# A change to a kernel

A Trainium2 kernel in raw Bass. Each change is traced through the code before it is run; then its result is given, and at the end why.

## The inputs

From the reference program:

~~~python
D_MODEL = 1024
BATCH = 1
SEQ = 256
DEPTH = 1
HEAD_DIM = 64
N_HEADS_FOX = 8
N_HEADS_MOBA = 8
FOX_WIDTH = N_HEADS_FOX * HEAD_DIM
MOBA_WIDTH = N_HEADS_MOBA * HEAD_DIM
MIX_WIDTH = FOX_WIDTH + MOBA_WIDTH
IN_WIDTH = 3 * FOX_WIDTH + 3 * MOBA_WIDTH + N_HEADS_FOX
Q_BLOCK = 128
MOBA_BLOCK = 256
MOBA_TOPK = 3
MOBA_Q_CHUNK = 64
NUM_BUCKETS = 32
MAX_DISTANCE = 128
N_EXPERTS = 32
TOP_K = 4
D_EXPERT = D_MODEL
SWIGLU_LIMIT = 7.0
SWIGLU_ALPHA = 1.702
EXPERT_ROW_BLOCK = 128
RMS_EPS = 1e-6
D_FF = 2816
F_GROUPS = 4
F_GROUP_CH = 128
F_WIDTH = F_GROUPS * F_GROUP_CH
DA_HEADS = 4
DA_HEAD_DIM = 64
DA_V_DIM = 2 * DA_HEAD_DIM
QK_WIDTH = DA_HEADS * 2 * DA_HEAD_DIM
V_WIDTH = DA_HEADS * DA_V_DIM
GATE_WIDTH = 2 * D_MODEL
IN_WIDTH_2 = F_WIDTH + 2 * QK_WIDTH + V_WIDTH + GATE_WIDTH
REL_BUCKETS = 32
REL_MAX_DIST = 128
NORM_EPS = 1e-6
SUBLN_EPS = 1e-5
_drawn_inputs = setup_inputs
def setup_inputs(seed=0):
    out = dict(first_inputs(seed))
    for name, value in second_inputs(seed + 1).items():
        if name != "x":
            out[name + "_2"] = value
    return out
def setup_inputs(seed=0):
    import zlib
    import numpy as np
    out = dict(_drawn_inputs(seed))
    spreads = {}
    factors = {'g_post_ffn': 3.39,
     'b_router': 2.841,
     'b_gate_up': 8.0,
     'b_down': 8.0,
     'ffn1_norm_2': 6.884,
     'mix_norm_2': 4.402,
     'lambda_q2_2': 37.52,
     'lambda_k2_2': 200.0,
     'subln_g_2': 179.325,
     'ffn2_norm_2': 29.562,
     'final_norm_2': 22.516,
     'rel_bias_2': 7.101,
     'lambda_k1_2': 4.118}
    for name, (base, spread) in spreads.items():
        noise = np.random.default_rng([zlib.crc32(name.encode()), seed]).standard_normal(out[name].shape)
        drawn = base * np.exp(spread * noise) if base else spread * noise
        out[name] = jnp.asarray(drawn.astype(out[name].dtype))
    for name, factor in factors.items():
        out[name] = (out[name] * factor).astype(out[name].dtype)
    return out
~~~

## The kernel

This version passes the check below. Parts that the changes do not touch are left out, as marked.

~~~python
import math
from contextlib import ExitStack
import concourse.bass as bass
import numpy as np
from concourse import mybir
F32 = mybir.dt.float32
I32 = mybir.dt.int32
U32 = mybir.dt.uint32
ALU = mybir.AluOpType
ACT = mybir.ActivationFunctionType
AX = mybir.AxisListType.X
P = 128
T = 256
TT = T // P
D = 1024
KT = D // P
HALF = 512
DH = 64
# ... lines 19 to 26 stand in the diff
LAMBDA_INIT = 0.8 - 0.6 * math.exp(-0.3 * 0)
SLOTS = 4
SLAB = KT * D
# ... lines 30 to 32 left out
C_ID, C_FLIP, C_MASK, C_TRI, C_OH, C_IOTA, C_END = 0, 128, 256, 384, 896, 1152, 1280
R_C, R_GPM, R_GPF, R_F1, R_MN, R_F2, R_ADA, R_SUB, R_END = 0, 8, 16, 24, 32, 40, 48, 96, 97
def tables():
# ... lines 36 to 40 left out
    t = np.arange(T)
    for tt in range(TT):
# ... lines 43 to 49 stand in the diff
        f[:, st * 2 * T:st * 2 * T + T] = np.cos(a)
        f[:, st * 2 * T + T:(st + 1) * 2 * T] = np.sin(a)
# ... lines 52 to 55 left out
def two_blocks(nc, a, const1, const2, out):
    with ExitStack() as ctx:
        def sb(name, cols, parts=P, dt=F32):
            return ctx.enter_context(nc.sbuf_tensor(name, [parts, cols], dt))
        sems = {}
        def sem(name):
            if name not in sems:
                sems[name] = ctx.enter_context(nc.semaphore(name))
            return sems[name]
        PS = ctx.enter_context(nc.psum_tensor("PS", [P, 8, HALF], F32))
        ring = sb("ring", SLOTS * SLAB)
        X = sb("X", TT * D)[:, :].rearrange("p (t d) -> p t d", t=TT)
        XNf = sb("XN", TT * D)
        XN = XNf[:, :].rearrange("p (t d) -> p t d", t=TT)
        HTf = sb("HT", KT * T)
        HT = HTf[:, :].rearrange("p (k t) -> p k t", k=KT)
        ARENA_COLS = 13270
        arena = sb("arena", ARENA_COLS)
        K1 = sb("ident", P)
        IOTA = sb("iota", P)
        ONES = sb("ones", P)
        VALS = sb("vals", 32 * 4)
        VC = sb("veccols", 104)
        AB = sb("adacols", 32)
        ST = sb("stats", 96)
        COND = sb("cond", 8)
        CNT = ctx.enter_context(nc.sbuf_tensor("counts", [1, NE + 2], I32))
        toeplitz_dram = nc.dram_tensor("toeplitz_rows", (8, 384), F32, kind="Internal").ap()
        def area(off, *shape, parts=P):
            n = int(np.prod(shape))
            assert off + n <= ARENA_COLS
            v = arena[0:parts, off:off + n]
            if len(shape) == 2:
                v = v.rearrange("p (a b) -> p a b", a=shape[0])
            elif len(shape) == 3:
                v = v.rearrange("p (a b c) -> p a b c", a=shape[0], b=shape[1])
            return v
        ident = K1[:, :]
        ones = ONES[:, :]
# ... lines 95 to 103 left out
        TRI = area(11776, TT, T)
# ... lines 105 to 111 left out
        GB = HTf[0:64, D:2 * D].rearrange("p (a b) -> p a b", a=2)
        OH = area(4096, T, parts=NE)
        RB1 = area(4352, 8, parts=NE)
        VROWS = area(4480, P, parts=R_END)
# ... lines 116 to 140 stand in the diff
        REL = area(1300, TT, T)
        RTMP = area(0, TT, T)
        GS = area(4096, KT, T)
# ... lines 144 to 147 left out
        CS = area(11264, TT, 2 * T)
        CC = area(12288, 2, P)
# ... lines 150 to 157 left out
        LAMR = area(12800, 4, DH, parts=1)
        MG = area(3072, HALF)
        def slab_view(g):
            s = g % SLOTS
            return ring[:, s * SLAB:(s + 1) * SLAB].rearrange("p (k n) -> p k n", k=KT)
        ADA, WIN, WOUT, MOE0 = [0, 1, 5, 6, 7, 8], [2, 3, 4], 9, 10
        FF1 = MOE0 + 3 * NE
# ... lines 165 to 187 left out
        def unit(kind, slab, n0, eng, op, dst, tt=0, gate_tile=None, gate=0, guard=0):
# ... lines 189 to 208 left out
        def ffn_units(base):
            used = [0] * KT
            for j in range(3):
                n = min(KT, FT - j * KT)
                gates = [unit("T", base + 2 * j, t * P, "A", "silu", GS[:, t, :], guard=used[t]) for t in range(n)]
# ... lines 214 to 228 left out
        release = {}
        for n, g in enumerate(ADA):
            release[g] = (sem("ada_rows_mm"), n + 1)
        for u in units:
            release[u["slab"]] = (sem("unit_mm"), u["i"] + 1)
        release[WOUT] = (sem("wo_mm"), 1)
        for b, base in enumerate((FF1, FF2)):
            for j in range(3):
                release[base + 6 + j] = (sem("down_mm"), 3 * b + j + 1)
        release[WFA] = release[WFA + 1] = (sem("branches_mm"), KT)
# ... lines 239 to 266 stand in the diff
            def expert_source(m, e):
                if m % 3 == 2:
                    return a["w_down"][0, bass.ds(e, 1)].rearrange("o (k p) n -> p (o k) n", p=P)
                w = a["w_gate_up"][0, bass.ds(e, 1)].rearrange("o (k p) n -> p (o k) n", p=P)
                return w[:, :, (m % 3) * D:(m % 3 + 1) * D]
            def load(g):
# ... lines 273 to 295 stand in the diff
            sp.wait_ge(sem("stored"), 16)
        @block.gpsimd
        def _(pool):
            def load(dst, src, s):
                with nc.allow_non_contiguous_dma(reason="a few small vectors"):
# ... lines 301 to 308 stand in the diff
                 bass.AP(tensor=a["rel_bias_2"].tensor, offset=a["rel_bias_2"].offset, ap=[[0, P], [P, 1], [1, P]]),
                 "vals_in")
# ... lines 311 to 315 left out
            for n, (part, g) in enumerate(((2, "g_post_mix"), (5, "g_post_ffn"))):
# ... lines 317 to 320 left out
                    pool.wait_ge(sem("ada_row"), 3)
                for h in range(2):
# ... lines 323 to 338 stand in the diff
                ins.then_inc(sem("pool_step"), 1)
                pool.wait_ge(sem("pool_step"), step[0])
            pool.wait_ge(sem("pos_parts"), 1)
# ... lines 342 to 348 left out
            link(pool.tensor_scalar(BK, REL, 0.0, 16.0, ALU.is_gt, ALU.mult))
            link(pool.tensor_scalar(RTMP, BK, 0.125, -1.0, ALU.mult, ALU.add))
            link(pool.tensor_tensor(REL, REL, RTMP, ALU.mult))
            for step_at in TWO_SIDED:
# ... lines 353 to 363 stand in the diff
        @block.scalar
# ... lines 365 to 379 stand in the diff
                for u in units[u0:u1]:
                    if u["eng"] != "A":
                        continue
                    src = PS[:, u["i"] % 4, 0:(T if u["kind"] == "T" else HALF)]
# ... lines 384 to 391 left out
            def norm(k, version, scale, bias):
                if version:
                    act.wait_ge(sem("x_ver"), version)
                else:
                    act.wait_ge(sem("x_in"), 16)
                for tt in range(TT):
                    f(XN[:, tt, :], X[:, tt, :], ACT.Square, accum_out=ST[:, tt:tt + 1]).then_inc(sem("norm_ssq"), 1)
# ... lines 399 to 402 left out
                for n, kt in enumerate((2, 3, 6, 7)):
                    act.wait_ge(sem("norm_turned"), KT // 2 * k + kt // 2 + 1)
                    src = PS[:, kt // 2, (kt % 2) * T:(kt % 2 + 1) * T]
# ... lines 406 to 442 left out
            act.wait_ge(sem("wo_mm"), 1)
            post_norm(0)
            norm(1, 1, AB[:, 24:32], AB[:, 16:24])
            for tt in range(TT):
                act.wait_ge(sem("router_max"), tt + 1)
                f(RT[:, tt, 16:20], RT[:, tt, 0:4], ACT.Exp, bias=RT[:, tt, 24:25],
                  accum_out=RT[:, tt, 25:26]).then_inc(sem("router_exp"), 1)
# ... lines 450 to 464 stand in the diff
                    n = act.value_load(CNT[0:1, bass.ds(e, 1)], min_val=0, max_val=T)
                    def gate(c):
                        act.wait_ge(sem("gate_min"), done(e, c))
                        act.wait_ge(sem("gated"), before(e, c))
# ... lines 469 to 488 stand in the diff
            norm(3, 3, VC[:, R_MN:R_MN + 8], None)
            copy_units(m2[0], m3[0])
# ... lines 491 to 495 left out
            for t in range(8 + 1):
                if t < 8:
# ... lines 498 to 504 left out
                    for c in range(2):
                        ins = f((PA, PB)[b][:, c, :], PS[:, 2 * b + c, 0:T], ACT.Exp,
                                bias=ST[:, 28 + 2 * b + c:29 + 2 * b + c],
# ... lines 508 to 527 left out
        def _(pe):
            mm = nc.tensor.matmul
# ... lines 530 to 554 left out
            def by_token(lhs, g, nk, first, last, s):
                w = slab_view(g)
                for tt in range(TT):
                    for h in range(2):
                        for k in range(nk):
                            ins = mm(PS[:, 4 + 2 * tt + h, :], lhs[:, k, tt * P:(tt + 1) * P],
                                     w[:, k, h * HALF:(h + 1) * HALF], start=first and k == 0, stop=last and k == nk - 1,
                                     skip_group_check=True)
# ... lines 563 to 583 left out
            def ada_spread(part, h):
# ... lines 585 to 587 left out
                else:
                    pe.wait_ge(sem("gg_half"), 1 if part == 2 else 3)
# ... lines 590 to 596 stand in the diff
            pe.wait_ge(sem("cond"), 1)
            pe.wait_ge(sem("ones"), 1)
# ... lines 599 to 609 left out
            for tt in range(TT):
                for k in range(KT):
                    mm(PS[:, 7, tt * 8:tt * 8 + 8], HT[:, k, tt * P:(tt + 1) * P], WF[:, k, :], start=k == 0, stop=False)
# ... lines 613 to 618 stand in the diff
            pe.wait_ge(sem("cum"), 1)
            pe.wait_ge(sem("unit_A"), m1[1])
# ... lines 621 to 625 left out
            for t in range(NHEAD + 2):
                if t < NHEAD:
# ... lines 628 to 633 left out
                    for qt in range(TT):
                        keys = P * (qt + 1)
                        bank = PS[:, b, P * qt:P * qt + keys]
# ... lines 637 to 666 left out
            slab_wait(pe, WOUT)
            by_token(MIXT, WOUT, KT, True, True, sem("wo_mm"))
            norm(1)
            pe.wait_ge(sem("router_in"), 32)
# ... lines 671 to 685 left out
            mm(PS[0:1, 5, 2 * NE:3 * NE], ones[:, 0:1], MK[:, 1, :], start=False, stop=True).then_inc(sem("rank_mm"), 1)
# ... lines 687 to 691 left out
            pe.wait_ge(sem("bdn_in"), 16)
            for tt in range(TT):
                for h in range(2):
                    ins = mm(PS[:, 4 + 2 * tt + h, :], GTT[:, tt * P:(tt + 1) * P], BDN[:, h * HALF:(h + 1) * HALF],
                             start=True, stop=False, skip_group_check=True)
            ins.then_inc(sem("bias_out_mm"), 1)
            for s in ("xt_mm", "gate_mm", "up_mm", "hidt_mm", "sgt_mm", "expert_down_mm", "combined"):
                pe.sem_inc(sem(s), 1)
# ... lines 700 to 781 stand in the diff
                    last = units[u1 - 1]["ordinal"] - (FT - KT * j - nk)
                    pe.wait_ge(sem("unit_D"), last)
                    slab_wait(pe, base + 6 + j)
                    by_token(HID[:, KT * j:KT * j + nk, :], base + 6 + j, nk, j == 0, j == 2, sem("down_mm"))
# ... lines 786 to 790 left out
            pe.wait_ge(sem("four_in"), 32)
# ... lines 792 to 810 left out
            mm(PS[:, 7, 0:1], ones[0:1, :], ST[0:1, 79:80], start=True, stop=True).then_inc(sem("lam_mm"), 1)
            for t in range(8 + 2):
                if t < 8:
# ... lines 814 to 816 left out
                    for c in range(2):
                        bank = PS[:, 2 * b + c, 0:T]
# ... lines 819 to 860 left out
            by_token(MT, WOUT2, KT, True, True, sem("wo_mm"))
# ... lines 862 to 865 left out
        def _(dve):
# ... lines 867 to 872 left out
            def stt(out_, in0, scalar, in1, op0, op1):
                return v.scalar_tensor_tensor(out=out_, in0=in0, scalar=scalar, in1=in1, op0=op0, op1=op1)
# ... lines 875 to 881 left out
                        ins = v.tensor_scalar(u["dst"], src, DH ** -0.5, None, ALU.mult)
                    elif u["op"] == "mul":
                        dve.wait_ge(sem("unit_A"), u["gate"])
                        ins = v.tensor_tensor(u["dst"], src, u["gate_tile"], ALU.mult)
                    else:
                        ins = v.tensor_copy(u["dst"], src)
# ... lines 888 to 925 left out
                ins.then_inc(sem("x_ver"), 1)
# ... lines 927 to 931 left out
                ins.then_inc(sem("x_ver"), 1)
# ... lines 933 to 960 left out
            v.memset(ones, 1.0).then_inc(sem("ones"), 1)
# ... lines 962 to 977 left out
            v.tensor_scalar(FEX[:, 2, :], FEX[:, 2, :], 1.0, None, ALU.add).then_inc(sem("forget_one"), 1)
# ... lines 979 to 1009 left out
                    v.tensor_copy(MIXT[o:o + DH, h // 2, :], PS[o:o + DH, 4 + h % 2, 0:T]).then_inc(sem("att_out"), 1)
# ... lines 1011 to 1016 stand in the diff
                link(v.max(r[:, 0:8], LG[:, tt, :]))
                v.tensor_scalar(r[:, 24:25], r[:, 0:1], -1.0, None, ALU.mult).then_inc(sem("router_max"), 1)
                link(v.max_index(IXU[:, tt, :], r[:, 0:8], LG[:, tt, :]))
                link(v.tensor_copy(r[:, 8:16], IXU[:, tt, :]))
# ... lines 1021 to 1034 left out
            v.memset(POS, -1000.0).then_inc(sem("chosen"), 1)
            for h in range(2):
                dve.wait_ge(sem("htok_mm"), 1 + h)
                v.tensor_copy(XN[:, 0, h * HALF:(h + 1) * HALF], PS[:, h, :]).then_inc(sem("htok_D"), 1)
            dve.wait_ge(sem("rank_mm"), 1)
            rank = PS[:, 5, 0:2 * NE].rearrange("p (t e) -> p t e", t=TT)
# ... lines 1041 to 1048 stand in the diff
            dve.wait_ge(sem("pos_in"), 32)
            v.tensor_scalar(POS_HI, POS_RAW, 16, None, ALU.arith_shift_right)
# ... lines 1051 to 1119 stand in the diff
            copy_units(m1[0], m2[0])
            dve.wait_ge(sem("down_mm"), 3)
            add_result(0.5)
            norm(3, VC[:, R_MN:R_MN + 8], None)
            copy_units(m2[0], m3[0])
            dve.wait_ge(sem("lam_in"), 64)
# ... lines 1126 to 1131 left out
            v.tensor_scalar(ST[0:1, 79:80], ST[0:1, 78:79], -1.0, -LAMBDA_INIT, ALU.mult, ALU.add).then_inc(sem("lam_row"), 1)
# ... lines 1133 to 1139 left out
            for t in range(8 + 1):
# ... lines 1141 to 1146 left out
                if t >= 1:
# ... lines 1148 to 1152 left out
                    stt(pr[:, 0, :], pr[:, 0, :], r[:, 0:1], pr[:, 1, :], ALU.mult, ALU.add).then_inc(sem("diff_norm"), 1)
# ... lines 1154 to 1171 left out
            dve.wait_ge(sem("wo_mm"), 2)
# ... lines 1173 to 1175 left out
            dve.wait_ge(sem("down_mm"), 6)
# ... lines 1177 to 1198 left out
~~~

## The check

Each version is built for the chip and then run in the instruction-level simulator with its race detector on. The run must end, and the outputs must be finite and agree with the reference within bounds. A version can fail by a data race, a semaphore race, a deadlock, NaN or inf, wrong values, a read of memory that it has not written, or a refusal by the build. The simulator fills memory that was never written with NaN and refuses most reads of bytes that still belong to an earlier tile.

## Change 1, to the kernel above

~~~diff
--- before.py
+++ after.py
@@ -19,8 +19,12 @@
 NHEAD = 16
 NE = 32
 TOPK = 4
-CH = 64
+CH = 32
 NCH = T // CH
+QUARTERS = P // CH
+QC = D // QUARTERS
+GR = P
+NGR = T // GR
 DFF = 2816
 FT = DFF // P
 NEG = -1.0e30
@@ -43,7 +47,7 @@
         k[:, C_TRI + tt * T:C_TRI + (tt + 1) * T] = (tt * P + i)[:, None] <= t[None, :]
     bucket = np.searchsorted(CAUSAL_BUCKETS, T - 1 - t, side="right")
     k[:NE, C_OH:C_OH + T] = np.arange(NE)[:, None] == bucket[None, :]
-    k[:, C_IOTA:C_IOTA + P] = i % CH
+    k[:, C_IOTA:C_IOTA + P] = i
     f = np.zeros((P, 5 * T), np.float32)
     for st in range(TT):
         a = 2 * np.pi * ((st * P + i)[:, None] * t[None, :] % T) / T
@@ -116,25 +120,27 @@
         BK = area(12752, TT, T)
         FEX = area(10240, 3, 16)
         MIXT = XNf[:, :].rearrange("p (k t) -> p k t", k=KT)
-        BGU = area(3072, 2 * D)
-        GA = [area(5120 + 512 * c, HALF) for c in range(NCH)]
-        HIDT = [area(7168 + 512 * c, 4, P) for c in range(NCH)]
-        XTE = [HTf[:, 512 * c:512 * (c + 1)].rearrange("p (k j) -> p k j", k=KT) for c in range(NCH)]
-        SEL = [area(9216 + 128 * c, TT, CH) for c in range(NCH)]
-        GC, SIG, UC, YSB = (area(9728 + 512 * j, HALF) for j in range(4))
-        SG = area(11776, TT, P)
-        SGT = area(12032, T)
-        ESEL = [area(12288, CH), area(12352, CH)]
-        POS = area(12416, NCH, TT, 33)
-        GT = area(12680, TT, 33)
+        YS = area(3072, NGR, D)
+        GA = [area(5120 + QC * c, QC) for c in range(NCH)]
+        HIDT = [area(5120 + QC * c, 2, P) for c in range(NCH)]
+        BGU = area(7168, 2 * D)
+        XTE = [HTf[:, 1024 * g:1024 * (g + 1)].rearrange("p (k j) -> p k j", k=KT) for g in range(NGR)]
+        SEL = [area(9216 + 256 * g, TT, GR) for g in range(NGR)]
+        GC, SIG, UC = (area(9728 + QC * j, QC) for j in range(3))
+        SG = [area(10496 + 256 * g, TT, GR) for g in range(NGR)]
+        SGT = [area(11008 + 256 * g, T) for g in range(NGR)]
+        POS = area(11520, NGR, TT, 33)
+        GT = area(11652, TT, 33)
+        BKM = area(11776, TT * T)
+        ESEL = [area(12288 + CH * j, CH) for j in range(2)]
         WR = area(5120, KT, NE)
         BRR = area(5376, NE, parts=1)
-        BDN = area(7168, D, parts=NE)
-        GTT = area(8192, T, parts=NE)
-        LG = area(8448, TT, NE)
-        MK = area(8512, TT, NE)
-        RT = area(8576, TT, 64)
-        IXU = area(8704, TT, 8).bitcast(U32)
+        BDN = area(4096, D, parts=NE)
+        GTT = area(5440, T, parts=NE)
+        LG = area(5696, TT, NE)
+        MK = area(5760, TT, NE)
+        RT = area(5824, TT, 64)
+        IXU = area(5952, TT, 8).bitcast(U32)
         NP = T + TT
         POS_RAW, POS_HI, POS_LO = (arena[:, 260 * j:260 * j + NP].bitcast(I32) for j in range(3))
         POS_HF, POS_LF = (arena[:, 780 + 260 * j:780 + 260 * j + NP] for j in range(2))
@@ -239,28 +245,39 @@
         release[WOUT2] = (sem("wo_mm"), 2)
         expert_mm = [sem("gate_mm"), sem("up_mm"), sem("expert_down_mm")]
         slot_full = [sem(f"slot{s}_full") for s in range(SLOTS)]
-        def done(e, c):
+        def done(e, c=NCH - 1):
             return NCH * e + c + 2
-        def before(e, c):
+        def before(e, c=0):
             return NCH * e + c + 1
+        def g_done(e, g=NGR - 1):
+            return NGR * e + g + 2
+        def g_before(e, g=0):
+            return NGR * e + g + 1
         def slab_wait(eng, g):
             eng.wait_ge(slot_full[g % SLOTS], 16 * (g // SLOTS + 1))
         def moe_slab_wait(eng, i, j):
             g = MOE0 + j
             eng.wait_ge(slot_full[g % SLOTS], (3 * i + g // SLOTS + 1) * 16)
-        def chunks(eng, count, e, body, counted):
+        def steps(eng, count, body, counted, n, size, value):
             body(0)
             def level(c):
-                if c == NCH:
+                if c == n:
                     return
-                with eng.If(count > CH * c):
+                with eng.If(count > size * c):
                     body(c)
                     level(c + 1)
                 with eng.Else():
                     for s in counted:
-                        eng.wait_ge(s, done(e, c - 1))
-                        eng.sem_inc(s, NCH - c)
+                        eng.wait_ge(s, value(c - 1))
+                        eng.sem_inc(s, n - c)
             level(1)
+        def chunks(eng, count, e, body, counted):
+            steps(eng, count, body, counted, NCH, CH, lambda c: done(e, c))
+        def groups(eng, count, e, body, counted):
+            steps(eng, count, body, counted, NGR, GR, lambda g: g_done(e, g))
+        def result_tile(c, t):
+            r = CH * (c % (GR // CH))
+            return YS[r:r + CH, c // (GR // CH), QC * t:QC * (t + 1)]
         block = ctx.enter_context(nc.Block())
         @block.sync
         def _(sp):
@@ -273,23 +290,50 @@
                 if g >= SLOTS:
                     if MOE0 <= g - SLOTS < FF1:
                         m = g - SLOTS - MOE0
-                        sp.wait_ge(expert_mm[m % 3], done(m // 3, NCH - 1))
+                        sp.wait_ge(expert_mm[m % 3], done(m // 3))
                     else:
                         sp.wait_ge(*release[g - SLOTS])
                 m = g - MOE0
                 src = expert_source(m, m // 3) if MOE0 <= g < FF1 else sources[g]
                 dst = slab_view(g)[:, 0:src.shape[1], 0:src.shape[2]]
                 sp.dma_start(dst, src).then_inc(slot_full[g % SLOTS], 16)
-            for g in range(MOE0 + SLOTS):
-                load(g)
+            def small(dst, src, s):
+                sp.dma_start(dst, src).then_inc(sem(s), 16)
+            with nc.allow_non_contiguous_dma(reason="a few small vectors"):
+                small(VROWS[R_C:R_C + 8], a["c"].rearrange("o (k p) -> (o k) p", p=P), "vec_in")
+                for r, n in ((R_GPM, "g_pre_mix"), (R_GPF, "g_pre_ffn"), (R_F1, "ffn1_norm_2"), (R_MN, "mix_norm_2"),
+                             (R_F2, "ffn2_norm_2"), (R_ADA, "b_ada"), (R_SUB, "subln_g_2")):
+                    v = a[n].rearrange("o (k p) -> (o k) p", p=P)
+                    small(VROWS[r:r + v.shape[0]], v, "vec_in")
+                small(K1[:, :], const1[:, C_ID:C_ID + P], "k_in")
+                small(X, a["x"][0].rearrange("(t p) d -> p t d", p=P), "x_in")
+                small(OH, const1[0:NE, C_OH:C_OH + T], "oh_in")
+                small(RB1, a["rel_bias"], "oh_in")
+                for g in range(WOUT + SLOTS):
+                    load(g)
+                sp.wait_ge(*release[WOUT])
+                small(WR, a["w_router"][0].rearrange("(k p) n -> p k n", p=P), "router_in")
+                small(BRR, a["b_router"], "router_in")
+                small(BDN, a["b_down"][0], "bdn_in")
+                small(BGU[0:NE], a["b_gate_up"][0], "bgu_in")
+                pos = a["positions_2"]
+                small(POS_RAW[:, 0:T], bass.AP(tensor=pos.tensor, offset=pos.offset, ap=[[0, P], [1, T]]), "pos_in")
+                small(POS_RAW[:, T:NP], pos.rearrange("o (t p) -> p (o t)", p=P), "pos_in")
+            load(WOUT + SLOTS)
             with sp.Fori(0, NE // 4 - 1) as i:
                 for j in range(12):
-                    sp.wait_ge(expert_mm[j % 3], i * (4 * NCH) + done(j // 3, NCH - 1))
+                    sp.wait_ge(expert_mm[j % 3], i * (4 * NCH) + done(j // 3))
                     g = MOE0 + SLOTS + j
                     m = SLOTS + j
                     e = i * 4 + m // 3
                     sp.dma_start(slab_view(g), expert_source(m, e)).then_inc(slot_full[g % SLOTS], 16)
             for g in range(MOE0 + 3 * NE - 8, N_SLABS):
+                if g == FF1 + 8 + SLOTS:
+                    sp.wait_ge(*release[g - SLOTS])
+                    sp.dma_start(CS, const2[:, 0:4 * T].rearrange("p (t n) -> p t n", t=TT)).then_inc(sem("four_in"), 16)
+                    sp.dma_start(CC, const2[:, 4 * T:5 * T].rearrange("p (a b) -> p a b", a=2)).then_inc(sem("four_in"), 16)
+                    for j, n in enumerate(("lambda_q1_2", "lambda_k1_2", "lambda_q2_2", "lambda_k2_2")):
+                        sp.dma_start(LAMR[:, j, :], a[n]).then_inc(sem("lam_in"), 16)
                 load(g)
             sp.wait_ge(sem("result_ready"), 2)
             sp.dma_start(out[0].rearrange("(t p) d -> p t d", p=P), XN).then_inc(sem("stored"), 16)
@@ -301,8 +345,6 @@
                     pool.dma_start(dst, src).then_inc(sem(s), 16)
             load(MASK, const1[:, C_MASK:C_MASK + P], "mask_in")
             load(FLIP, const1[:, C_FLIP:C_FLIP + P], "mask_in")
-            load(OH, const1[0:NE, C_OH:C_OH + T], "oh_in")
-            load(RB1, a["rel_bias"], "oh_in")
             load(WF, a["w_in"][0][:, 3 * D:3 * D + 8].rearrange("(k p) n -> p k n", p=P), "wf_in")
             load(BROW, a["b_forget"], "wf_in")
             load(VALS[:, :].rearrange("p (o n) -> p o n", o=1),
@@ -323,16 +365,9 @@
                     load(GB[32 * h:32 * h + 1, 0, :], a["b_ada"][:, part * D + h * HALF:part * D + (h + 1) * HALF], "gb_in")
                     load(GB[32 * h:32 * h + 1, 1, :], a[g][:, h * HALF:(h + 1) * HALF], "gb_in")
             pool.wait_ge(sem("wo_mm"), 1)
-            load(WR, a["w_router"][0].rearrange("(k p) n -> p k n", p=P), "router_in")
-            load(BRR, a["b_router"], "router_in")
-            load(BDN, a["b_down"][0], "bdn_in")
-            pool.wait_ge(sem("x_ver"), 1)
-            pool.memset(BGU, 0.0).then_inc(sem("bgu_zero"), 1)
-            pool.wait_ge(sem("bgu_zero"), 1)
-            load(BGU[0:NE], a["b_gate_up"][0], "bgu_in")
-            pos = a["positions_2"]
-            load(POS_RAW[:, 0:T], bass.AP(tensor=pos.tensor, offset=pos.offset, ap=[[0, P], [1, T]]), "pos_in")
-            load(POS_RAW[:, T:NP], pos.rearrange("o (t p) -> p (o t)", p=P), "pos_in")
+            for r in (NE, 2 * NE):
+                pool.memset(BGU[r:2 * r], 0.0).then_inc(sem("bgu_zero"), 1)
+            pool.wait_ge(sem("bgu_zero"), 2)
             step = [0]
             def link(ins):
                 step[0] += 1
@@ -353,11 +388,6 @@
                 link(pool.tensor_scalar(RTMP, REL, float(step_at), None, ALU.is_ge))
                 link(pool.tensor_tensor(BK, BK, RTMP, ALU.add))
             pool.memset(BIAS2, 0.0).then_inc(sem("buckets_ready"), 1)
-            pool.wait_ge(sem("down_mm"), 3)
-            load(CS, const2[:, 0:4 * T].rearrange("p (t n) -> p t n", t=TT), "four_in")
-            load(CC, const2[:, 4 * T:5 * T].rearrange("p (a b) -> p a b", a=2), "four_in")
-            for j, n in enumerate(("lambda_q1_2", "lambda_k1_2", "lambda_q2_2", "lambda_k2_2")):
-                load(LAMR[:, j, :], a[n], "lam_in")
             pool.wait_ge(sem("x_ver"), 4)
             load(FNR, bass.AP(tensor=a["final_norm_2"].tensor, offset=a["final_norm_2"].offset, ap=[[0, P], [1, D]]),
                  "fnr_in")
@@ -365,15 +395,8 @@
         def _(act):
             def load(dst, src, s):
                 act.dma_start(dst, src).then_inc(sem(s), 16)
-            load(X, a["x"][0].rearrange("(t p) d -> p t d", p=P), "x_in")
-            load(VROWS[R_C:R_C + 8], a["c"].rearrange("o (k p) -> (o k) p", p=P), "vec_in")
-            for r, n in ((R_GPM, "g_pre_mix"), (R_GPF, "g_pre_ffn"), (R_F1, "ffn1_norm_2"), (R_MN, "mix_norm_2"),
-                         (R_F2, "ffn2_norm_2"), (R_ADA, "b_ada"), (R_SUB, "subln_g_2")):
-                v = a[n].rearrange("o (k p) -> (o k) p", p=P)
-                load(VROWS[r:r + v.shape[0]], v, "vec_in")
-            load(K1[:, :], const1[:, C_ID:C_ID + P], "k_in")
-            load(IOTA[:, :], const1[:, C_IOTA:C_IOTA + P], "k_in")
-            load(TRI, const1[:, C_TRI:C_TRI + 2 * T].rearrange("p (t n) -> p t n", t=TT), "k_in")
+            load(IOTA[:, :], const1[:, C_IOTA:C_IOTA + P], "tri_in")
+            load(TRI, const1[:, C_TRI:C_TRI + 2 * T].rearrange("p (t n) -> p t n", t=TT), "tri_in")
             def f(out_, in_, func=ACT.Copy, **kw):
                 return nc.scalar.activation(out_, in_, func, **kw)
             def copy_units(u0, u1):
@@ -450,15 +473,16 @@
             for h in range(2):
                 act.wait_ge(sem("htok_mm"), 3 + h)
                 f(XN[:, 1, h * HALF:(h + 1) * HALF], PS[:, 2 + h, :]).then_inc(sem("htok_A"), 1)
-            for s in ("sig", "xt_sb", "hidt_sb", "sgt_sb"):
+            for s in ("sig", "xt_sb", "hidt_sb", "sgt_sb", "y_A"):
                 act.sem_inc(sem(s), 1)
             act.wait_ge(sem("routed"), 1)
-            def gathered(e, n):
-                def body(c):
-                    act.wait_ge(sem("xt_mm"), done(e, c))
-                    f(XTE[c], PS[:, 2, :].rearrange("p (k j) -> p k j", k=KT)).then_inc(sem("xt_sb"), 1)
-                chunks(act, n, e, body, [sem("xt_sb")])
-            gathered(0, act.value_load(CNT[0:1, 0:1], min_val=0, max_val=T))
+            def gathered(e):
+                def body(g):
+                    act.wait_ge(sem("xt_mm"), g_done(e, g))
+                    f(XTE[g], PS[:, 0:2, :].rearrange("p b (k j) -> p (b k) j", k=KT // 2)).then_inc(sem("xt_sb"), 1)
+                return body
+            n0 = act.value_load(CNT[0:1, 0:1], min_val=0, max_val=T)
+            groups(act, n0, 0, gathered(0), [sem("xt_sb")])
             with act.Fori(0, NE // 4) as i:
                 for q in range(4):
                     e = i * 4 + q
@@ -469,20 +493,25 @@
                         f(SIG, GC, ACT.Sigmoid, scale=1.702).then_inc(sem("sig"), 1)
                     chunks(act, n, e, gate, [sem("sig")])
                     nn = act.value_load(CNT[0:1, bass.ds(e + 1, 1)], min_val=0, max_val=T)
-                    def next_x(c):
-                        act.wait_ge(sem("xt_mm"), done(e + 1, c))
-                        act.wait_ge(sem("up_mm"), done(e, c))
-                        f(XTE[c], PS[:, 2, :].rearrange("p (k j) -> p k j", k=KT)).then_inc(sem("xt_sb"), 1)
-                    chunks(act, nn, e + 1, next_x, [sem("xt_sb")])
+                    act.wait_ge(sem("up_mm"), done(e))
+                    groups(act, nn, e + 1, gathered(e + 1), [sem("xt_sb")])
+                    act.wait_ge(sem("combined"), g_before(e))
+                    def selections(g):
+                        act.wait_ge(sem("sgt_mm"), g_done(e, g))
+                        f(SGT[g], PS[:, 3, 0:T]).then_inc(sem("sgt_sb"), 1)
+                    groups(act, n, e, selections, [sem("sgt_sb")])
                     def turn(c):
                         act.wait_ge(sem("hidt_mm"), done(e, c))
-                        act.wait_ge(sem("expert_down_mm"), before(e, c))
-                        f(HIDT[c], PS[:, 3, :].rearrange("p (k j) -> p k j", k=4)).then_inc(sem("hidt_sb"), 1)
-                        act.wait_ge(sem("sgt_mm"), done(e, c))
-                        act.wait_ge(sem("combined"), before(e, c))
-                        f(SGT, PS[:, 0, 0:T]).then_inc(sem("sgt_sb"), 1)
-                    chunks(act, n, e, turn, [sem("hidt_sb"), sem("sgt_sb")])
-            act.wait_ge(sem("combined"), done(NE - 1, NCH - 1))
+                        f(HIDT[c], PS[:, 2 + c % 2, 0:2 * P].rearrange("p (k j) -> p k j", k=2)).then_inc(sem("hidt_sb"), 1)
+                    chunks(act, n, e, turn, [sem("hidt_sb")])
+                    def result(c):
+                        act.wait_ge(sem("expert_down_mm"), done(e, c))
+                        for t in (2, 3):
+                            ins = f(result_tile(c, t), PS[CH * t:CH * (t + 1), c % 2, 0:QC])
+                        ins.then_inc(sem("y_A"), 1)
+                    act.wait_ge(sem("y_zero"), 1)
+                    chunks(act, n, e, result, [sem("y_A")])
+            act.wait_ge(sem("combined"), g_done(NE - 1))
             post_norm(1)
             norm(2, 2, VC[:, R_F1:R_F1 + 8], None)
             copy_units(m1[0], m2[0])
@@ -590,7 +619,7 @@
                 mm(PS[:, 7, :], ones[0:1, :], MR[1][:, h * HALF:(h + 1) * HALF], start=True,
                    stop=True).then_inc(sem("spread_mm"), 1)
             pe.wait_ge(sem("vec_in"), 16 * 8)
-            pe.wait_ge(sem("k_in"), 16 * 3)
+            pe.wait_ge(sem("k_in"), 16)
             nc.tensor.transpose(PS[:, 7, 0:R_END], VROWS, ident[0:R_END, 0:R_END]).then_inc(sem("vec_mm"), 1)
             pe.wait_ge(sem("oh_in"), 32)
             mm(PS[0:8, 5, 0:T], RB1, OH, start=True, stop=True).then_inc(sem("trow_mm"), 1)
@@ -613,6 +642,7 @@
                 ins = mm(PS[:, 7, tt * 8:tt * 8 + 8], ones[0:1, :], BROW, start=False, stop=True)
             ins.then_inc(sem("f_mm"), 1)
             pe.wait_ge(sem("forget_log"), 1)
+            pe.wait_ge(sem("tri_in"), 32)
             for tt in range(TT):
                 ins = mm(PS[0:8, 7, 0:T], FEX[:, 1, tt * 8:tt * 8 + 8], TRI[:, tt, :], start=tt == 0, stop=tt == 1)
             ins.then_inc(sem("cum_mm"), 1)
@@ -700,82 +730,99 @@
             pe.wait_ge(sem("htok_A"), 2)
             pe.wait_ge(sem("htok_D"), 2)
             def gather(e):
-                def body(c):
-                    pe.wait_ge(sem("sel"), done(e, c))
-                    pe.wait_ge(sem("xt_sb"), before(e, c))
+                def body(g):
+                    pe.wait_ge(sem("sel"), g_done(e, g))
+                    if g:
+                        pe.wait_ge(sem("xt_sb"), g_done(e, g - 1))
                     for k in range(KT):
                         for tt in range(TT):
-                            ins = mm(PS[:, 2, k * CH:(k + 1) * CH], XN[:, tt, k * P:(k + 1) * P], SEL[c][:, tt, :],
-                                     start=tt == 0, stop=tt == 1)
+                            ins = mm(PS[:, k // 4, (k % 4) * GR:(k % 4 + 1) * GR], XN[:, tt, k * P:(k + 1) * P],
+                                     SEL[g][:, tt, :], start=tt == 0, stop=tt == 1)
                     ins.then_inc(sem("xt_mm"), 1)
                 return body
-            def hidden(bank, col0, c, w, par):
-                for h in range(2):
-                    mm(PS[64 * h:64 * h + CH, bank, :], ESEL[par], BGU[:, col0 + h * HALF:col0 + (h + 1) * HALF],
-                       start=True, stop=False)
+            def quarters(bank, lhs, w, bias=None):
+                if bias is not None:
+                    col0, selector = bias
+                    for t in range(QUARTERS):
+                        mm(PS[CH * t:CH * (t + 1), bank, 0:QC], selector, BGU[:, col0 + t * QC:col0 + (t + 1) * QC],
+                           start=True, stop=False)
                 for k in range(KT):
-                    for h in range(2):
-                        ins = mm(PS[64 * h:64 * h + CH, bank, :], XTE[c][:, k, :], w[:, k, h * HALF:(h + 1) * HALF],
-                                 start=False, stop=k == KT - 1)
+                    for t in range(QUARTERS):
+                        ins = mm(PS[CH * t:CH * (t + 1), bank, 0:QC], lhs(k), w[:, k, t * QC:(t + 1) * QC],
+                                 start=bias is None and k == 0, stop=k == KT - 1)
                 return ins
+            def slots(c):
+                o = CH * (c % (GR // CH))
+                return lambda k: XTE[c // (GR // CH)][:, k, o:o + CH]
             pe.wait_ge(sem("bgu_in"), 16)
+            pe.wait_ge(sem("bgu_zero"), 2)
             n0 = pe.value_load(CNT[0:1, 0:1], min_val=0, max_val=T)
-            chunks(pe, n0, 0, gather(0), [sem("xt_mm")])
+            groups(pe, n0, 0, gather(0), [sem("xt_mm")])
             with pe.Fori(0, NE // 4) as i:
                 for q in range(4):
                     e = i * 4 + q
                     n = pe.value_load(CNT[0:1, bass.ds(e, 1)], min_val=0, max_val=T)
                     moe_slab_wait(pe, i, 3 * q)
                     pe.wait_ge(sem("esel"), e + 1)
+                    pe.wait_ge(sem("y_D"), before(e))
+                    pe.wait_ge(sem("y_A"), before(e))
+                    pe.wait_ge(sem("xt_sb"), g_done(e))
                     def gate(c):
-                        pe.wait_ge(sem("xt_sb"), done(e, c))
-                        pe.wait_ge(sem("gate_min"), before(e, c))
-                        if c == 0:
-                            pe.wait_ge(sem("sgt_sb"), before(e, 0))
-                        hidden(0, 0, c, slab_view(MOE0 + 3 * q), q % 2).then_inc(sem("gate_mm"), 1)
+                        if c >= 2:
+                            pe.wait_ge(sem("gate_min"), done(e, c - 2))
+                        quarters(c % 2, slots(c), slab_view(MOE0 + 3 * q), (0, ESEL[q % 2])).then_inc(sem("gate_mm"), 1)
                     chunks(pe, n, e, gate, [sem("gate_mm")])
                     moe_slab_wait(pe, i, 3 * q + 1)
+                    pe.wait_ge(sem("hidt_sb"), before(e))
+                    pe.wait_ge(sem("sgt_sb"), g_before(e))
                     def up(c):
-                        pe.wait_ge(sem("up_clip"), before(e, c))
-                        if c == 0:
-                            pe.wait_ge(sem("y_sb"), before(e, 0))
-                        hidden(1, D, c, slab_view(MOE0 + 3 * q + 1), q % 2).then_inc(sem("up_mm"), 1)
+                        if c >= 2:
+                            pe.wait_ge(sem("up_clip"), done(e, c - 2))
+                        quarters(2 + c % 2, slots(c), slab_view(MOE0 + 3 * q + 1), (D, ESEL[q % 2])).then_inc(sem("up_mm"), 1)
                     chunks(pe, n, e, up, [sem("up_mm")])
                     nn = pe.value_load(CNT[0:1, bass.ds(e + 1, 1)], min_val=0, max_val=T)
-                    chunks(pe, nn, e + 1, gather(e + 1), [sem("xt_mm")])
+                    pe.wait_ge(sem("gate_min"), done(e))
+                    groups(pe, nn, e + 1, gather(e + 1), [sem("xt_mm")])
+                    pe.wait_ge(sem("up_clip"), done(e))
+                    def selections(g):
+                        pe.wait_ge(sem("sel_gates"), g_done(e, g))
+                        if g:
+                            pe.wait_ge(sem("sgt_sb"), g_done(e, g - 1))
+                        for tt in range(TT):
+                            ins = nc.tensor.transpose(PS[:, 3, tt * P:(tt + 1) * P], SG[g][:, tt, :], ident)
+                        ins.then_inc(sem("sgt_mm"), 1)
+                    groups(pe, n, e, selections, [sem("sgt_mm")])
+                    def turn(c):
+                        pe.wait_ge(sem("hid"), done(e, c))
+                        if c == 1:
+                            pe.wait_ge(sem("sgt_sb"), g_done(e))
+                        if c >= 2:
+                            pe.wait_ge(sem("hidt_sb"), done(e, c - 2))
+                        for j in range(2):
+                            ins = nc.tensor.transpose(PS[:, 2 + c % 2, j * P:(j + 1) * P], GA[c][:, j * P:(j + 1) * P], ident)
+                        ins.then_inc(sem("hidt_mm"), 1)
+                    chunks(pe, n, e, turn, [sem("hidt_mm")])
+                    moe_slab_wait(pe, i, 3 * q + 2)
+                    pe.wait_ge(sem("xt_sb"), g_done(e + 1))
                     def down(c):
-                        pe.wait_ge(sem("hid"), done(e, c))
-                        pe.wait_ge(sem("hidt_sb"), before(e, c))
-                        for j in range(4):
-                            ins = nc.tensor.transpose(PS[:, 3, j * P:(j + 1) * P], GA[c][:, j * P:(j + 1) * P], ident)
-                        ins.then_inc(sem("hidt_mm"), 1)
-                        pe.wait_ge(sem("sel_gates"), done(e, c))
-                        if c == 0:
-                            pe.wait_ge(sem("gate_min"), done(e, NCH - 1))
-                        pe.wait_ge(sem("sgt_sb"), before(e, c))
-                        for tt in range(TT):
-                            ins = nc.tensor.transpose(PS[:, 0, tt * P:(tt + 1) * P], SG[:, tt, :], ident)
-                        ins.then_inc(sem("sgt_mm"), 1)
-                        if c == 0:
-                            moe_slab_wait(pe, i, 3 * q + 2)
-                            pe.wait_ge(sem("up_clip"), done(e, NCH - 1))
                         pe.wait_ge(sem("hidt_sb"), done(e, c))
-                        pe.wait_ge(sem("y_sb"), before(e, c))
-                        w = slab_view(MOE0 + 3 * q + 2)
-                        for k in range(KT):
-                            lhs = HIDT[c][:, k % 4, (k // 4) * CH:(k // 4 + 1) * CH]
-                            for h in range(2):
-                                ins = mm(PS[64 * h:64 * h + CH, 1, :], lhs, w[:, k, h * HALF:(h + 1) * HALF],
-                                         start=k == 0, stop=k == KT - 1)
-                        ins.then_inc(sem("expert_down_mm"), 1)
-                        pe.wait_ge(sem("y_sb"), done(e, c))
-                        pe.wait_ge(sem("sgt_sb"), done(e, c))
+                        if c >= 2:
+                            pe.wait_ge(sem("y_D"), done(e, c - 2))
+                            pe.wait_ge(sem("y_A"), done(e, c - 2))
+                        quarters(c % 2, lambda k: HIDT[c][:, k % 2, (k // 2) * CH:(k // 2 + 1) * CH],
+                                 slab_view(MOE0 + 3 * q + 2)).then_inc(sem("expert_down_mm"), 1)
+                    chunks(pe, n, e, down, [sem("expert_down_mm")])
+                    def combine(g):
+                        last = GR // CH * (g + 1) - 1
+                        pe.wait_ge(sem("sgt_sb"), g_done(e, g))
+                        pe.wait_ge(sem("y_D"), done(e, last))
+                        pe.wait_ge(sem("y_A"), done(e, last))
                         for tt in range(TT):
                             for h in range(2):
-                                ins = mm(PS[:, 4 + 2 * tt + h, :], SGT[64 * h:64 * h + CH, tt * P:(tt + 1) * P],
-                                         YSB[64 * h:64 * h + CH, :], start=False, stop=False, skip_group_check=True)
+                                ins = mm(PS[:, 4 + 2 * tt + h, :], SGT[g][:, tt * P:(tt + 1) * P],
+                                         YS[:, g, h * HALF:(h + 1) * HALF], start=False, stop=False, skip_group_check=True)
                         ins.then_inc(sem("combined"), 1)
-                    chunks(pe, n, e, down, [sem("hidt_mm"), sem("sgt_mm"), sem("expert_down_mm"), sem("combined")])
+                    groups(pe, n, e, combine, [sem("combined")])
             def down_products(b, base, u1):
                 for j in range(3):
                     nk = min(KT, FT - KT * j)
@@ -1011,6 +1058,7 @@
             post_norm(0, GGM)
             norm(1, AB[:, 24:32], AB[:, 16:24])
             dve.wait_ge(sem("router_mm"), 1)
+            dve.wait_ge(sem("tri_in"), 32)
             link(v.tensor_copy(LG, PS[:, 4, 0:2 * NE].rearrange("p (t e) -> p t e", t=TT)))
             for tt in range(TT):
                 r = RT[:, tt, :]
@@ -1041,8 +1089,8 @@
             dve.wait_ge(sem("chosen"), 1)
             link(stt(POS[:, 0, :, 0:NE], rank, 999.0, MK, ALU.add, ALU.mult))
             link(v.tensor_scalar(POS[:, 0, :, 0:NE], POS[:, 0, :, 0:NE], -1000.0, None, ALU.add))
-            for c in range(1, NCH):
-                v.tensor_scalar(POS[:, c, :, 0:NE], POS[:, 0, :, 0:NE], -float(CH * c), None, ALU.add)
+            for g in range(1, NGR):
+                v.tensor_scalar(POS[:, g, :, 0:NE], POS[:, 0, :, 0:NE], -float(GR * g), None, ALU.add)
             v.tensor_copy(CNT[0:1, 0:NE], PS[0:1, 5, 2 * NE:3 * NE]).then_inc(sem("routed"), 1)
             dve.wait_ge(sem("gates_mm"), 1)
             v.tensor_copy(GTT, PS[0:NE, 6, 0:T]).then_inc(sem("gates_sb"), 1)
@@ -1051,69 +1099,72 @@
             link(v.tensor_scalar(POS_LO, POS_RAW, 65535, None, ALU.bitwise_and))
             v.tensor_copy(POS_HF, POS_HI)
             v.tensor_copy(POS_LF, POS_LO).then_inc(sem("pos_parts"), 1)
-            for s in ("sel", "gate_min", "gated", "up_clip", "hid", "sel_gates", "y_sb", "bias2"):
+            for s in ("sel", "gate_min", "gated", "up_clip", "hid", "sel_gates", "y_D", "bias2"):
                 dve.sem_inc(sem(s), 1)
             dve.wait_ge(sem("routed"), 1)
             def select(e):
-                def body(c):
+                def body(g):
                     for tt in range(TT):
-                        ins = v.tensor_scalar(SEL[c][:, tt, :], IOTA[:, 0:CH], POS[:, c, tt, bass.ds(e, 1)], None,
+                        ins = v.tensor_scalar(SEL[g][:, tt, :], IOTA[:, 0:GR], POS[:, g, tt, bass.ds(e, 1)], None,
                                               ALU.is_equal)
                     ins.then_inc(sem("sel"), 1)
                 return body
             n0 = dve.value_load(CNT[0:1, 0:1], min_val=0, max_val=T)
-            chunks(dve, n0, 0, select(0), [sem("sel")])
+            groups(dve, n0, 0, select(0), [sem("sel")])
             v.tensor_scalar(ESEL[0], ones[:, 0:CH], ident[:, 0:1], None, ALU.mult).then_inc(sem("esel"), 1)
+            dve.wait_ge(sem("bias_out_mm"), 1)
+            v.memset(YS, 0.0).then_inc(sem("y_zero"), 1)
+            dve.wait_ge(sem("y_zero"), 1)
             dve.wait_ge(sem("buckets_ready"), 1)
             with dve.Fori(0, NE // 4) as i:
                 for q in range(4):
                     e = i * 4 + q
                     n = dve.value_load(CNT[0:1, bass.ds(e, 1)], min_val=0, max_val=T)
+                    dve.wait_ge(sem("expert_down_mm"), before(e))
                     def gate(c):
                         dve.wait_ge(sem("gate_mm"), done(e, c))
                         dve.wait_ge(sem("sig"), before(e, c))
                         dve.wait_ge(sem("gated"), before(e, c))
-                        if c == 0:
-                            dve.wait_ge(sem("bias2"), e * 2 + 1)
-                        v.tensor_scalar(GC, PS[:, 0, :], 7.0, None, ALU.min).then_inc(sem("gate_min"), 1)
+                        v.tensor_scalar(GC, PS[:, c % 2, 0:QC], 7.0, None, ALU.min).then_inc(sem("gate_min"), 1)
                         dve.wait_ge(sem("sig"), done(e, c))
                         dve.wait_ge(sem("gate_min"), done(e, c))
-                        if c == 0:
-                            dve.wait_ge(sem("hidt_mm"), before(e, 0))
                         v.tensor_tensor(GA[c], GC, SIG, ALU.mult).then_inc(sem("gated"), 1)
                     chunks(dve, n, e, gate, [sem("gate_min"), sem("gated")])
-                    dve.wait_ge(sem("up_mm"), before(e, 0))
-                    v.tensor_scalar(ESEL[(q + 1) % 2], ones[:, 0:CH], ident[:, bass.ds(e + 1, 1)], None, ALU.mult).then_inc(sem("esel"), 1)
-                    dve.wait_ge(sem("xt_mm"), done(e, NCH - 1))
+                    dve.wait_ge(sem("up_mm"), before(e))
+                    v.tensor_scalar(ESEL[(q + 1) % 2], ones[:, 0:CH], ident[:, bass.ds(e + 1, 1)], None,
+                                    ALU.mult).then_inc(sem("esel"), 1)
+                    dve.wait_ge(sem("xt_mm"), g_done(e))
                     nn = dve.value_load(CNT[0:1, bass.ds(e + 1, 1)], min_val=0, max_val=T)
-                    chunks(dve, nn, e + 1, select(e + 1), [sem("sel")])
+                    groups(dve, nn, e + 1, select(e + 1), [sem("sel")])
+                    def gates(g):
+                        for tt in range(TT):
+                            ins = v.tensor_scalar(SG[g][:, tt, :], IOTA[:, 0:GR], POS[:, g, tt, bass.ds(e, 1)],
+                                                  GT[:, tt, bass.ds(e, 1)], ALU.is_equal, ALU.mult)
+                        ins.then_inc(sem("sel_gates"), 1)
+                    dve.wait_ge(sem("sgt_mm"), g_before(e))
+                    groups(dve, n, e, gates, [sem("sel_gates")])
                     def up(c):
                         dve.wait_ge(sem("up_mm"), done(e, c))
                         dve.wait_ge(sem("hid"), before(e, c))
-                        v.tensor_scalar(UC, PS[:, 1, :], 7.0, -7.0, ALU.min, ALU.max).then_inc(sem("up_clip"), 1)
+                        v.tensor_scalar(UC, PS[:, 2 + c % 2, 0:QC], 7.0, -7.0, ALU.min, ALU.max).then_inc(sem("up_clip"), 1)
                         dve.wait_ge(sem("up_clip"), done(e, c))
                         dve.wait_ge(sem("gated"), done(e, c))
                         stt(GA[c], UC, 1.0, GA[c], ALU.add, ALU.mult).then_inc(sem("hid"), 1)
                     chunks(dve, n, e, up, [sem("up_clip"), sem("hid")])
+                    dve.wait_ge(sem("combined"), g_before(e))
                     def result(c):
-                        dve.wait_ge(sem("sgt_mm"), before(e, c))
-                        for tt in range(TT):
-                            for d in range(2):
-                                ins = v.tensor_scalar(SG[:, tt, d * CH:(d + 1) * CH], IOTA[:, 0:CH],
-                                                      POS[:, c, tt, bass.ds(e, 1)], GT[:, tt, bass.ds(e, 1)],
-                                                      ALU.is_equal, ALU.mult)
-                        ins.then_inc(sem("sel_gates"), 1)
                         dve.wait_ge(sem("expert_down_mm"), done(e, c))
-                        dve.wait_ge(sem("combined"), before(e, c))
-                        v.tensor_copy(YSB, PS[:, 1, :]).then_inc(sem("y_sb"), 1)
-                    chunks(dve, n, e, result, [sem("sel_gates"), sem("y_sb")])
+                        for t in (0, 1):
+                            ins = v.tensor_copy(result_tile(c, t), PS[CH * t:CH * (t + 1), c % 2, 0:QC])
+                        ins.then_inc(sem("y_D"), 1)
+                    chunks(dve, n, e, result, [sem("y_D")])
                     dve.wait_ge(sem("bias2"), e * 2 + 1)
-                    v.tensor_scalar(GC, BK.rearrange("p a b -> p (a b)"), IOTA[:, bass.ds(e, 1)], None,
+                    v.tensor_scalar(BKM, BK.rearrange("p a b -> p (a b)"), IOTA[:, bass.ds(e, 1)], None,
                                     ALU.is_equal).then_inc(sem("bias2"), 1)
                     dve.wait_ge(sem("bias2"), e * 2 + 2)
                     for h in range(4):
                         acc = BIAS2[:, h, :, :].rearrange("p a b -> p (a b)")
-                        ins = stt(acc, GC, VALS[:, bass.ds(e * 4 + h, 1)], acc, ALU.mult, ALU.add)
+                        ins = stt(acc, BKM, VALS[:, bass.ds(e * 4 + h, 1)], acc, ALU.mult, ALU.add)
                     ins.then_inc(sem("bias2"), 1)
             post_norm(1, GGF)
             norm(2, VC[:, R_F1:R_F1 + 8], None)
~~~

### Trace

1. The diff, in order.
   - Constants: CH 64→32, so NCH=8; QUARTERS=4, QC=256, GR=128, NGR=2.
   - Table: C_IOTA holds `i` instead of `i % CH`.
   - Arena: YS, GA/HIDT, BGU, SEL, SG, SGT, POS, GT, BKM, ESEL, BDN, GTT, LG, MK, RT and IXU move or appear.
   - Helpers: `done`/`before` per chunk, `g_done`/`g_before` per group, `steps`, `result_tile`.
   - Loads: most small ones move to sync; `tri_in` is split from `k_in`.
   - Pool: memsets BGU rows 32..127 only.
   - Scalar, tensor and vector expert loops: rewritten over PSUM banks 0 to 3, with y_A, y_D and y_zero.

2. Arena overlaps. YS is 3072..5120, GA[c] is 5120+256c up to 7168, BGU 7168..9216, SEL 9216..9728, GC/SIG/UC 9728..10496, SG 10496..11008, SGT 11008..11520. POS is 2·2·33=132 columns, 11520..11652; GT ends at 11718; BKM is 11776..12288; ESEL ends at 12352; BK starts at 12752. Among the live overlaps are YS on BDN, GA on WR/BRR/GTT/LG/MK/RT/IXU, HIDT on GA, and BKM on TRI.

3. Does the YS memset destroy BDN? `dve.wait_ge(sem("bias_out_mm"), 1)` precedes `v.memset(YS, 0.0)`, and the BDN product raises that semaphore. GTT is read by the same product. The first GA write comes later on the same vector queue. TRI is read by the rank products, whose result the vector engine waits for before it writes BKM.

4. Does the early load into 4096..5120, 7168..9216 or 0..258 hit a live tile? BDN, BGU and positions now wait only for `wo_mm` 1, where BGU and positions formerly also followed `x_ver` 1. Attention results are consumed by then. The addresses of GGM, GGF and any post_norm scratch are left out, so an overlap with GGM is neither shown nor excluded.

5. Startup loads. `vec_in` gets 1+7=8 transfers, `oh_in` 2, `k_in` 1, matching `16 * 8`, 32 and 16. IOTA and TRI raise `tri_in` to 32; the tensor engine waits before `cum_mm`, and the vector engine before routing. Any left-out `k_in` wait is unseen. Sync loads slabs 0..12, waits `wo_mm` 1, issues the router loads, then slab 13. Slabs 10..12 need releases of 6..8, all ada rows, so nothing there waits on the router. The final constants wait `release[FF1+8]`, which is `down_mm` 3, as before.

6. Is BGU fully written? Rows 0..31 come by DMA; `for r in (NE, 2 * NE)` fills 32..63 and 64..127. The tensor engine waits `bgu_in` 16 and `bgu_zero` 2. ESEL selects row e and the rest multiply zeros.

7. Counts. Each semaphore starts with +1: `y_A` is in the scalar list, `y_D` in the vector list. Expert 0: chunk c finishes at c+2, the last at 9; `before(1)`=9. Groups finish at 2 and 3; `g_before(1)`=3. Middle, e=16: done(16,7)=137. Last, e=31: done=257, g_done=65. With count 40, chunk 0 and chunk 1 run, then Else waits done(e,1) and adds 8−2=6, giving the right total. Sync uses `i * (4 * NCH) + done(j // 3)`: for i=0, j=11 it waits 33, expert 3's end.

8. Banks 0 and 1 hold gathered tokens, gate, then down. `gather(e+1)` comes after `gate_min` done(e); group 1 waits for `xt_sb` of group 0. Gate c≥2 waits `gate_min` of c−2. Down comes after `xt_sb` g_done(e+1), and c≥2 waits both y_D and y_A of c−2. The next gate waits both at `before(e)`. Initially, `htok_D` and `htok_A` at 2 clear them.

9. Banks 2 and 3 hold up, gate selections, then turns. Up waits `hidt_sb` before(e) and `sgt_sb` g_before(e). Selections in bank 3 wait `up_clip` done(e). Turn c=1 waits `sgt_sb` g_done(e); turn c=3 waits `hidt_sb` of c=1. If only chunk 0 runs, the bank-3 wait is skipped, but so is the write, and the next up waits anyway.

10. Bank conflict between vector and scalar in `result`? Both read bank c%2 together, the vector engine partitions 0..63 and the scalar engine 64..127. The Trainium skill's PSUM page measures different quadrants of one bank as clean. Their YS destinations are columns 0..511 and 512..1023, disjoint. That question closes.

11. Accumulation bits. `quarters` writes 32 partitions per t, one quadrant each; the PSUM page clears bits per bank and quadrant, so four `start` products do not disturb each other. In `gather`, start at a new k clears bits of finished columns only, not data. Column tiles at 0/32/64/96 are legal.

12. Indices. GA row 32t+s column x is hidden unit 256t+x of slot s. Transposing block j gives `HIDT[c][:, j, 32t+s]`, unit 256t+128j+p. Down uses j=k%2, t=k//2: unit 128k+p, matching `w[:, k]`. `result_tile` places chunk 5 at group 1, rows 32..63, which SG[1] numbers as slots 160..191 through POS minus 128. IOTA 0..127 supports this, and the bias mask uses only columns 0..31.

13. Aliases across experts. Scalar writes HIDT[c] after `hidt_mm` done(e,c), when GA[c] is consumed. The vector engine rewrites GA after `expert_down_mm` before(e). SGT and YS rewrites wait `combined` g_before(e) on each writer; SG waits `sgt_mm` g_before(e); XTE waits `up_mm` done(e); SEL waits `xt_mm` g_done(e); ESEL waits `up_mm` before(e).

14. Can the order cycle? Tensor runs gate, up, gather, selections, turn, down, combine. Vector runs gate, select, gates, up, result. Scalar runs gate, gathered, selections, turn, result. Vector's up needs nothing issued after tensor's up. Scalar's gather waits for all of up, which needs only vector's up. Down needs turns already issued, and results follow down chunk by chunk. No cycle forms.

15. Unwritten YS rows? `y_zero` precedes both writers: scalar waits it, vector waits its own. Combine reads all 128 rows, so unused rows are zero or old finite values times zero selections. Expert 32 uses POS column 32, filled by the memset.

16. Weighing: no printed line yields a fault. The riskiest new access is the shared read of bank c%2, closed by the split at `for t in (0, 1)` and `for t in (2, 3)` plus the double wait in `down`. The residual doubt is the earlier loads against unseen addresses. The forecast is a pass.

Verdict before the run: it passes the check (chance of passing: 77 in 100).

### Result

The version passed the check.

## Why change 1 passed

A near version failed with a data race:

~~~text
RaceCondition: Serialization hazard (Pool instruction with Q7 core 0 writing SBUF partitions 32-47 then Pool instruction with Q7 core 2 writing SBUF partitions 32-47): the earlier instruction is Pool instruction #20 and engine Pool is only synchronized with Pool instructions through #4 when the current instruction issues; two Q7 cores both reading, or both writing, the same 16 SBUF partitions at the same time can corrupt data and hang the Pool engine (seen on trn2 hardware). Make the Pool engine wait for the earlier instruction's completion before it issues the current one.
Earlier instruction:
[cut]
~~~

From that version to this one:

~~~diff
--- before.py
+++ after.py
@@ -368,4 +368,5 @@
             for r in (NE, 2 * NE):
                 pool.memset(BGU[r:2 * r], 0.0).then_inc(sem("bgu_zero"), 1)
+            pool.wait_ge(sem("bgu_zero"), 2)
             step = [0]
             def link(ins):
~~~

The place where it could most easily break is the new pair of Pool memsets. The old code cleared all of `BGU` in one memset; this one runs `pool.memset(BGU[r:2 * r], 0.0)` for r = 32 and r = 64. Q7 cores are counted from the operand's start partition, so in the first memset core 0 writes partitions 32-47. In a Pool instruction starting at partition 0, those partitions belong to core 2. The two memsets touch disjoint rows.

What keeps it right is `pool.wait_ge(sem("bgu_zero"), 2)`: both memsets must complete before the position arithmetic starts. The near version differs only by lacking that line. Its message names core 0, then core 2, both writing partitions 32-47, with Pool synchronized only through #4 while the earlier instruction is #20. That fits the r = 32 memset; the later instruction is likely an early one of the position chain, since its identity is cut. The `pos_parts` wait orders nothing here, because the vector engine raises it without waiting for the memsets.

The deciding rule, two cores writing the same 16 partitions, comes from the message. The Trainium skill's GPSIMD page supplies its ground: consecutive Pool instructions are no barrier between cores. The former kernel had a wait on `bgu_zero` for 1 directly after its memset.

On a chip. No chip run of this version is shown, and a pass in the simulator leaves that open.

The trace in hindsight. No step decided the real risk. Step 1 lists the Pool memsets but omits the added wait on `bgu_zero`, and step 6 checks only the tensor engine as consumer, never the next Pool instruction. Step 16 names the shared bank read as riskiest; that closes, but it is not where the near version broke.

Step 14 is false in "which needs only vector's up": tensor's up stage also waits for its weight slab, `hidt_sb` at `before(e)` and `sgt_sb` at `g_before(e)`. Those two are earlier experts' work, so no cycle follows from them.

Step 4's "Attention results are consumed by then" rests on left-out lines, as does step 3's account of TRI's readers. The pass settles in the simulator the doubt about early loads over unseen addresses.

To carry over. When a Pool compute instruction is split or moved to a nonzero start partition, recount the Q7 cores from that start and check that Pool itself has a wait or an explicit drain for its completion before an instruction with another start reads the same partitions that it reads, or writes the same partitions that it writes.
